# A change to a kernel

A Trainium2 kernel in raw Bass. Each change is traced through the code before it is run; then its result is given, and at the end why.

## The inputs

From the reference program:

~~~python
D_MODEL = 1024
BATCH = 1
SEQ = 512
DEPTH = 1
DEC_BATCH = 8
DEC_SEQ = 8
PAST_LEN = 4096
PAGE_SIZE = 128
EPS = 1e-6
D_FF = ((8 * D_MODEL // 3 + 127) // 128) * 128
GLA_WIDTH = D_MODEL // 2
GLA_HEADS = 4
GLA_DV = GLA_WIDTH // GLA_HEADS
GLA_DK = GLA_DV // 2
GLA_QK_WIDTH = GLA_HEADS * GLA_DK
GLA_GATE_RANK = 16
GLA_TAU = 16.0
GLA_CHUNK = 16
S5_WIDTH = D_MODEL - GLA_WIDTH
S5_P = 16
S5_GROUPS = S5_WIDTH // S5_P
S5_N = 64
S5_DT_MIN = 0.001
S5_DT_MAX = 0.1
MIX_WIDTH = GLA_WIDTH + S5_WIDTH
CROSS_HEADS = 4
CROSS_DH = D_MODEL // CROSS_HEADS
MEM_LEN = 256
IN_SIZES = (GLA_QK_WIDTH, GLA_QK_WIDTH, GLA_WIDTH, GLA_GATE_RANK, GLA_WIDTH, S5_WIDTH)
IN_WIDTH = sum(IN_SIZES)
SPLIT_POINTS = tuple(int(s) for s in np.cumsum(IN_SIZES)[:-1])
kernel_name = "hymba_gla_s5_macaron_decode_step"
~~~

The reference program's inputs, by name, type and shape:

~~~text
x_prompt: float32 [1, 512, 1024]
x_sample: float32 [8, 8, 1024]
state_gla: float32 [1, 8, 4, 64, 128]
state_s5_re: float32 [1, 8, 32, 64]
state_s5_im: float32 [1, 8, 32, 64]
cache_mem_k: float32 [1, 8, 256, 4, 256]
cache_mem_v: float32 [1, 8, 256, 4, 256]
mem_prompt: float32 [1, 256, 1024]
g_ffn1: float32 [1, 1024]
w_ffn1_gu: float32 [1, 1024, 5632]
w_ffn1_down: float32 [1, 2816, 1024]
g_mix: float32 [1, 1024]
w_in: float32 [1, 1024, 2064]
w_gla_gate: float32 [1, 16, 256]
b_gla_gate: float32 [1, 256]
g_gla_out: float32 [1, 128]
s5_lambda_re: float32 [1, 32, 64]
s5_lambda_im: float32 [1, 32, 64]
s5_log_dt: float32 [1, 32]
s5_b_re: float32 [1, 32, 64, 16]
s5_b_im: float32 [1, 32, 64, 16]
s5_c_re: float32 [1, 32, 16, 64]
s5_c_im: float32 [1, 32, 16, 64]
s5_d: float32 [1, 32, 16]
s5_w_glu: float32 [1, 32, 16, 16]
s5_b_glu: float32 [1, 32, 16]
w_out: float32 [1, 1024, 1024]
g_cross: float32 [1, 1024]
g_mem: float32 [1, 1024]
w_cq: float32 [1, 1024, 1024]
w_ckv: float32 [1, 1024, 2048]
w_co: float32 [1, 1024, 1024]
g_ffn2: float32 [1, 1024]
w_ffn2_gu: float32 [1, 1024, 5632]
w_ffn2_down: float32 [1, 2816, 1024]
g_final: float32 [1024]
~~~

## The kernel

This version passes the check below. Parts that the changes do not touch are left out, as marked.

~~~python
import math
from contextlib import ExitStack
import concourse.bass as bass
from concourse import mybir
F32 = mybir.dt.float32
F32R = mybir.dt.float32r
I32 = mybir.dt.int32
ALU = mybir.AluOpType
ACT = mybir.ActivationFunctionType
AX = mybir.AxisListType.X
P = 128
D = 1024
KD = D // P
TP, NB, BT = 512, 8, 8
TS = NB * BT
T = TP + TS
# ... lines 17 to 22 left out
H, DK, DV, RANK = 4, 64, 128, 16
# ... lines 24 to 31 left out
M = 256
CD = 256
# ... lines 34 to 38 left out
MW = 10752
C_ID, C_SCAN, C_MASK, C_CHUNK, C_BATCH = 0, P, P + T, P + T + 7 * CH, P + T + 7 * CH + C5P
C_END = C_BATCH + NB
G_FFN1, G_MIX, G_CROSS, G_FFN2, G_FINAL, G_MEM = range(6)
def hymba_kernel(nc, A, O, consts):
    with ExitStack() as ctx:
        def sb(name, shape, dt=F32):
            return ctx.enter_context(nc.sbuf_tensor(name, shape, dt))
# ... lines 47 to 50 left out
        def S(name):
            if name not in sems:
                sems[name] = ctx.enter_context(nc.semaphore(name))
            return sems[name]
        cst = sb("cst", [P, C_END])
        ident = cst[:, C_ID:C_ID + P]
# ... lines 57 to 65 left out
        Xs = alias("Xs", 2 * KD * T)
        xh = sb("xh", [P, KD, T], F32R)
        xl = sb("xl", [P, KD, T], F32R)
        Hs = alias("Hs", 2 * KD * T)
# ... lines 70 to 81 left out
        AR = sb("AR", [P, 16 * T + MW])
        PR = AR[:, 0:16 * T].rearrange("p (f t) -> p f t", t=T)
        MM = AR[:, 16 * T:16 * T + MW]
        def view(base, at, *dims):
            n = 1
            for d in dims:
                n *= d
            v = base[:, at:at + n]
            if len(dims) == 1:
                return v
            names = "abcd"[:len(dims)]
            return v.rearrange(f"p ({' '.join(names)}) -> p {' '.join(names)}",
                               **{k: d for k, d in zip(names[1:], dims[1:])})
        PS = ctx.enter_context(nc.psum_tensor("PS", [P, 8, 512], F32))
        def bank(b, *dims, at=0, rows=P):
            n = 1
            for d in dims:
                n *= d
            v = PS[0:rows, :, :].rearrange("p b n -> p (b n)")[:, b * 512 + at:b * 512 + at + n]
            if len(dims) == 1:
                return v
            names = "abcd"[:len(dims)]
            return v.rearrange(f"p ({' '.join(names)}) -> p {' '.join(names)}",
                               **{k: d for k, d in zip(names[1:], dims[1:])})
# ... lines 106 to 146 left out
        ktmp = AR[0:P5, 0:G * P5].rearrange("p (g q) -> p g q", g=G)
        nat = view(MM, 5120, 4, P)
        nat2 = view(MM, 5632, 4, P)
        x0n = view(MM, 6144, 2, P)
        x0sn = view(MM, 6400, 2, P)
        u2 = view(Xs, 0, G, C5)
        SF = Xs[:, 2304:6400]
# ... lines 154 to 157 left out
        SG = Xs[:, 6400:8704]
        XS = view(SG, 0, G, C5)
        keep5 = view(SG, 0, G, C5P)
        wglu = view(Xs, 8704, 4, P)
        zin_tmp = SF[:, 2048:4096]
        zT = view(SG, 0, 4, T)
        sig = view(Xs, 0, T)
        sog = view(Xs, 576, T)
        s1o = view(MM, 8448, 3, P)
        Snew = view(AR, 12 * T, 2, NB, DV)
        KVT = view(MM, 0, 16, M)
        KVN = view(MM, 4096, 2, 2 * D)
        mh = view(ARr, 8 * T, KD, M)
        ml = view(ARr, 16 * T + 4608, KD, M)
        mnat = view(AR, 0, 2, D)
# ... lines 173 to 185 stand in the diff
        yst = view(MM, NT * D, 3, NT)
        xin = view(MM, 0, NT, D)
        gnat = us[0:6 * KD, 0:P]
        groups = []
        def add(kind, src, nblk, K, row0, cols, **kw):
            n0 = sum(g["n"] for g in groups)
            groups.append(dict(kind=kind, src=src, n=nblk, K=K, row0=row0, cols=cols, n0=n0, **kw))
        def ffn(which):
            f0 = 0
            for i, nf in enumerate(FGROUPS):
                add("gu", A[f"w_ffn{which}_gu"], 2 * nf, KD, 0, (f0 * P, F + f0 * P, P), f0=f0 + (which - 1) * FT)
                add("down", A[f"w_ffn{which}_down"], KD, nf, f0 * P, (0, P, 2 * P),
                    norm=(1 if which == 1 else 4) if i == 2 else None, half=True)
                f0 += nf
        ffn(1)
        add("proj", A["w_in"], 8, KD, 0, (0, P, 2 * P), f0=0, first=True)
        add("proj", A["w_in"], 8, KD, 0, (D + RANK, D + RANK + P, 2 * P), f0=8)
        add("down", A["w_out"], KD, KD, 0, (0, P, 2 * P), norm=2, half=False)
        add("kv", A["w_ckv"], 16, KD, 0, (0, P, 2 * P))
        add("q", A["w_cq"], KD, KD, 0, (0, P, 2 * P))
        add("down", A["w_co"], KD, KD, 0, (0, P, 2 * P), norm=3, half=False)
        ffn(2)
        W_IN, W_OUT, KV, W_Q, W_O, FFN2 = 6, 8, 9, 10, 11, 12
        MIX = "WWWW" + 4 * "KKKW" + "KKKK"
        mix = [(groups[W_OUT if c == "W" else KV], MIX[:i].count(c)) for i, c in enumerate(MIX)]
        M0 = groups[W_OUT]["n0"]
# ... lines 212 to 215 left out
        kb_in = [S(f"kb_in{i}") for i in range(4)]
# ... lines 217 to 220 left out
        mm_done = S("mm_done")
        ps_free = S("ps_free")
# ... lines 223 to 225 left out
        ss, rt, r_ready = S("ss"), S("rt"), S("r_ready")
        g_scaled, g_act, u_scaled, hid, hid_hi, hid_lo = (S(n) for n in (
            "g_scaled", "g_act", "u_scaled", "hid", "hid_hi", "hid_lo"))
        gla_out, s5_out, kv_out = S("gla_out"), S("s5_out"), S("kv_out")
# ... lines 230 to 243 left out
        def _(e):
            def load_x(k):
                e.dma_start(xin[:, 0:4, k * P:(k + 2) * P],
                            A["x_prompt"][0, :, k * P:(k + 2) * P].rearrange("(n p) d -> p n d", p=P)).then_inc(kb_in[k // 2], 16)
            def parameters(i):
                with nc.allow_non_contiguous_dma(reason="16-column rows of w_in, small parameters"):
                    if i == 1:
                        for a in range(2):
                            e.dma_start(nat2[0:G, 0, a * 64:(a + 1) * 64], A["s5_lambda_re"][0]).then_inc(S("d_s5"), 16)
                            e.dma_start(nat2[0:G, 1, a * 64:(a + 1) * 64], A["s5_lambda_im"][0]).then_inc(S("d_s5"), 16)
                        e.dma_start(sm[:, 0, :], A["s5_log_dt"].broadcast_to([P, G])).then_inc(S("d_s5"), 16)
                    if 2 <= i <= 3:
# ... lines 256 to 259 left out
                        e.dma_start(nat[:, :, 64 * a:64 * a + 64],
                                    A[("s5_c_re", "s5_c_im")[a]][0].rearrange("(j g) p n -> (g p) j n", j=4)).then_inc(S("d_s5"), 16)
                    if i == 4:
                        e.dma_start(dd, A["s5_d"][0].rearrange("g p -> p g")).then_inc(S("d_s5"), 16)
# ... lines 264 to 267 left out
                    if i == 5:
                        e.dma_start(wzg, A["w_in"][0, :, D:D + RANK].rearrange("(k p) r -> p k r", p=P)).then_inc(S("wzg_in"), 16)
                        e.dma_start(wgate[0:RANK, :], A["w_gla_gate"][0]).then_inc(S("d_gla"), 16)
                        e.dma_start(bgate, A["b_gla_gate"][0].rearrange("(f p) -> p f", p=P)).then_inc(S("d_gla"), 16)
                        e.dma_start(ggla, A["g_gla_out"][0].rearrange("(p a) -> p a", a=1)).then_inc(S("d_gla"), 16)
                        e.dma_start(bglu, A["s5_b_glu"][0].rearrange("(j g) p -> (g p) j", j=4)).then_inc(S("glu_in"), 16)
# ... lines 274 to 282 left out
            e.dma_start(ident, consts[:, C_ID:C_ID + P]).then_inc(S("mem_in"), 16)
            e.dma_start(xin[0:TS, 4, :], A["x_sample"].rearrange("b t d -> (b t) d")).then_inc(s_x, 16)
            load_x(0)
            load(0)
            load_x(2)
            load_x(4)
            load(1)
            load_x(6)
            e.dma_start(cst[:, C_SCAN:C_BATCH], consts[:, C_SCAN:C_BATCH]).then_inc(S("cst_in"), 16)
            for a in (0, TS):
# ... lines 293 to 300 stand in the diff
                    e.wait_ge(S("zt_mm"), L5)
                    for f in range(2):
                        e.dma_start(S0[:, f, :, :], A["state_gla"][0, :, 2 * f:2 * f + 2].rearrange("b q d e -> (q d) b e")).then_inc(S("s0_in"), 16)
                    e.wait_ge(S("s1o_ok"), 1)
                    for a, nm in enumerate(("re", "im")):
                        for j in range(2):
                            e.dma_start(O[f"s5_{nm}_s"][0].rearrange("(j b) g n -> j (b g) n", j=2)[j],
                                        s1o[:, j, 64 * a:64 * a + 64]).then_inc(s5_out, 16)
                        e.dma_start(O[f"s5_{nm}_p"][0, 0], s1o[0:G, 2, 64 * a:64 * a + 64]).then_inc(s5_out, 16)
# ... lines 310 to 326 stand in the diff
                w = min(P, T - j * P)
                e.wait_ge(S("yo_a" if j % 2 else "yo_d"), j // 2 + 1)
                dst = O["y_p"][0, j * P:(j + 1) * P, :] if j < 4 else O["y_s"].rearrange("b t d -> (b t) d")
                e.dma_start(dst, yo[0:w, j, :]).then_inc(y_out, 16)
            e.wait_ge(y_out, 16 * NT)
        @block.gpsimd
        def _(e):
            e.memset(mean_d[:], 1.0 / D).then_inc(s_const, 1)
# ... lines 335 to 350 left out
            TTT, TSC = e.tensor_tensor, e.tensor_scalar
            def own(ins):
                mark(ins, "pool_own")
# ... lines 354 to 382 left out
            def s5_parameters():
# ... lines 384 to 437 left out
                for out, U, V, p_r, p_i, n, name in ((WT, Bb, BV, prr, pir, L5, "wt_ok"), (CA, cU, cV, pr, pi, L5 + 1, "ca_ok")):
# ... lines 439 to 448 left out
                    e.sem_inc(S(name), 1)
# ... lines 450 to 467 left out
                for w in (1, 2, 4, 8, 16, 32):
                    times(tc[:, :, w:2 * w], sg[:, :, w:2 * w], tc[:, :, 0:w], sg[:, :, 0:w], wide(cs, w), wide(sn, w),
                          view(AR, 0, G, w), view(AR, 2048, G, w))
                    if w < 32:
                        double()
                own(TSC(sg[64:128], sg[64:128], -1.0, None, ALU.mult))
                e.sem_inc(S("tables_ok"), 1)
# ... lines 475 to 477 left out
            e.wait_ge(mm_done, groups[W_IN]["n0"] + 2)
            e.memset(TT, 0.0).then_inc(S("tt_zero"), 1)
            e.wait_ge(mm_done, groups[W_OUT]["n0"] + 2)
# ... lines 481 to 484 left out
            e.wait_ge(ps_free, groups[W_OUT]["n0"] + 2)
            mark(TSC(PR[:, 0:2, :], PR[:, 0:2, :], DK ** -0.5, None, ALU.mult), "q_ok")
            e.wait_ge(S("scan_ok"), 1)
            mark(e.memset(XS[:, :, 0:1], 0.0), "xs_ends")
            mark(e.tensor_copy(XS[:, :, C5P:C5], x0.rearrange("p b g -> p g b")), "xs_ends")
            e.wait_ge(S("xs_ok"), 2)
            e.memset(SCp, 0.0).then_inc(S("sc_zero"), 1)
            e.memset(SCs, 0.0).then_inc(S("sc_zero"), 1)
# ... lines 493 to 506 stand in the diff
        @block.tensor
        def _(e):
            mark = Mark(e)
            def mm(out, lhsT, rhs, start=True, stop=True, **kw):
                return e.matmul(out, lhsT, rhs, start=start, stop=stop, **kw)
            def dense(n, par, K, xa, xb, width=TH, parts=2, ready=None, first_k=0, inside=None, each=None):
                e.wait_ge(w_lo, n + 3)
                e.wait_ge(ps_free, n + 1)
                last = None
                for i in range(K):
# ... lines 517 to 519 left out
                    for wi, (w, x) in enumerate(((wh, xa), (wh, xb), (wl, xa))):
                        for j in range(parts):
                            last = mm(bank(2 * par + j, width), w[:, par, k * P:(k + 1) * P],
# ... lines 523 to 528 left out
                last.then_inc(mm_done, 1)
            def dense_group(gi, xa, xb, ready=None, in_first=None, **kw):
                g = groups[gi]
# ... lines 532 to 551 left out
            e.transpose(bank(1, 6 * KD), gnat, ident[0:6 * KD, 0:6 * KD]).then_inc(S("lam_mm"), 1)
            e.wait_ge(s_x, 16)
            def turn_x(k):
                e.wait_ge(kb_in[k // 2], 16)
# ... lines 556 to 567 left out
            def s5_turn():
                e.wait_ge(S("d_s5"), 16 * 12)
                e.transpose(bank(4, G), nat2[0:G, 0, :], ident[0:G, 0:G])
                e.transpose(bank(4, G, at=G), nat2[0:G, 1, :], ident[0:G, 0:G]).then_inc(S("lam_mm"), 1)
# ... lines 572 to 619 left out
            e.wait_ge(ps_free, groups[W_OUT]["n0"] + 2)
# ... lines 621 to 670 left out
            e.transpose(bank(2, P, at=2 * P, rows=G), sm[:, 14, :], ident).then_inc(S("s1_mm"), 1)
# ... lines 672 to 809 left out
            def turn_memory(k):
                if k == 0:
                    e.wait_ge(S("mem_ok"), 2)
                    e.wait_ge(S("snew_ok"), NB)
                if k >= 2:
                    e.wait_ge(S("memx_lo"), k - 1)
                for j in range(2):
                    last = e.transpose(bank(4 + k % 2, P, at=j * P), mnat[:, j, k * P:(k + 1) * P], ident)
                last.then_inc(S("memt_mm"), 1)
            for n, (g, i) in enumerate(mix, M0):
                if g is groups[KV]:
                    dense(n, n % 2, KD, mh, ml, width=M, parts=1, ready=(S("memx_lo"), 0) if i == 0 else None)
                elif i == 0:
# ... lines 823 to 826 left out
            def turn_kv(r):
                if r >= 2:
                    e.wait_ge(S("nat_ok"), r - 1)
                for j in range(4):
                    last = e.transpose(bank(6 + r % 2, P, at=j * P), KVT[:, 4 * (r % 4) + j, (r // 4) * P:(r // 4 + 1) * P], ident)
                last.then_inc(S("nat_mm"), 1)
            n0 = groups[W_Q]["n0"]
            dense(n0, 0, KD, xh, xl, ready=(x_lo, 16), inside=(lambda: rms(2), KD - 3))
            e.wait_ge(ps_free, n0 + 2)
# ... lines 836 to 918 stand in the diff
            def turn_out(j, k0, k1):
                w = min(P, T - j * P)
                for k in range(k0, k1):
                    e.wait_ge(S("yy_ok"), k + 1)
                    last = e.transpose(bank(YB[j], P, at=k * P, rows=w), yy[:, k, j * P:j * P + w], ident)
                return last
# ... lines 925 to 928 left out
            e.wait_ge(ps_free, groups[-1]["n0"] + groups[-1]["n"] + 2)
            turn_out(2, 0, KD - 1)
            e.wait_ge(acc_ready, 8 * 5)
            for j in range(NT):
                last = mm(bank(2, 1, at=j), acc[:, j * P:(j + 1) * P], mean_d[:, 0:1])
# ... lines 934 to 940 left out
        def _(e):
            mark = Mark(e)
            def conv(n):
# ... lines 944 to 947 left out
                e.wait_ge(mm_done, n + 1)
                e.activation(wh[:, n % 2, 0:K * P], raw[:, n % 4, 0:K * P], ACT.Copy).then_inc(w_hi, 1)
# ... lines 950 to 959 left out
            def norm_in(m, i, par):
                e.wait_ge(acc_ready, i * 2 + (8 * m + par - 1))
                k = i * 2 + par
                if m < 4:
                    e.activation(chunk(xh, k), chunk(h, k), ACT.Copy,
                                 scale=gains[:, gain_of[m], bass.ds(k, 1)]).then_inc(x_hi, 1)
                e.activation(sq[:, par, :], chunk(h, k), ACT.Square).then_inc(sq_ready, 1)
                if m == 4:
                    e.activation(chunk(yy, k), chunk(h, k), ACT.Copy,
                                 scale=gains[:, G_FINAL, bass.ds(k, 1)]).then_inc(S("yy_ok"), 1)
            def rms(m):
                e.wait_ge(ss, m + 1)
                mark(e.activation(R[:], bank(4, T), ACT.Ln, bias=eps[:]), "act_own")
                e.activation(R[:], R[:], ACT.Exp, scale=-0.5).then_inc(rt, 1)
            def ffn(gi, m):
                for i in range(len(FGROUPS)):
                    g, d = groups[gi + 2 * i], groups[gi + 2 * i + 1]
                    def hidden(i, n, par, g=g):
# ... lines 978 to 980 left out
                        else:
                            e.wait_ge(hid, i + (g["f0"] + 1))
                            e.activation(chunk(yh, i), us[:], ACT.Copy).then_inc(hid_hi, 1)
                    def down(i, n, par, d=d):
                        if d["norm"] is not None:
                            e.wait_ge(ps_free, n + 3)
# ... lines 987 to 996 left out
            for k in range(KD):
                e.wait_ge(x_ev, k + 1)
                e.activation(xh[:, k, :], h[:, k, :], ACT.Copy, scale=gains[:, G_FFN1, k:k + 1]).then_inc(x_hi, 1)
# ... lines 1000 to 1007 left out
            for r in range(8):
                e.wait_ge(S("win_mm"), r + 1)
                e.activation(Win[:, 4 * r:4 * r + 4, :], bank(4 + r % 2, 4, P), ACT.Copy).then_inc(S("win_ok"), 1)
# ... lines 1011 to 1016 left out
            with nc.allow_non_contiguous_dma(reason="16 columns a row"):
                e.wait_ge(S("tt_zero"), 2)
                for gi in range(8):
                    e.dma_start(wglu[16 * gi:16 * gi + 16, :, 16 * gi:16 * gi + 16],
                                A["s5_w_glu"][0].rearrange("(j g) p q -> g p j q", j=4)[gi]).then_inc(S("glu_in"), 16)
            for s in range(0, L5, 2):
                e.wait_ge(S("ut_mm"), s + 1)
                e.activation(UT[:, :, s, :], bank(s % 4, G, P5, rows=C5), ACT.Copy).then_inc(S("ut_ok"), 1)
            for r in (1, 3):
                e.wait_ge(S("u2_mm"), r + 1)
                e.activation(u2[:, 7 * r:7 * r + 7, :], bank(r, 7, C5), ACT.Copy).then_inc(S("u2_a"), 1)
            for r in range(5):
# ... lines 1029 to 1033 left out
                for a in (0, 64):
                    e.activation(dw[64 - a:128 - a], d[a:a + 64, :, 0:C5P], ACT.Copy).then_inc(S("dw_ok"), 1)
# ... lines 1036 to 1039 left out
            for half in range(2):
                gg = slice(16 * half, 16 * half + 16)
                e.wait_ge(S("scan_ok"), 1)
                e.activation(zin[0:64, gg, :], zz[64:128, gg, :], ACT.Copy).then_inc(S("swap_a"), 1)
            e.wait_ge(S("s1_ok"), 1)
            e.wait_ge(S("swap_a"), 2)
            for r in range(8):
                e.wait_ge(S("y_mm"), r + 1)
                for t in range(2):
                    e.activation(Y2[:, 4 * t:4 * t + 4, 64 * r:64 * r + 64].rearrange("p t (g q) -> p g t q", g=4),
                                 bank(r, 4, L5, P5, rows=C5)[:, :, 4 * t:4 * t + 4, :], ACT.Gelu_apprx_tanh).then_inc(S("y_g"), 1)
            def decay(lv):
                TL = T if LEVELS[lv] <= 4 else TP
                e.wait_ge(S("rel_ok"), 2 * lv + 2)
                e.activation(E[lv % 2][:, :, 0:TL], E[lv % 2][:, :, 0:TL], ACT.Exp, scale=1.0 / TAU).then_inc(S("e_ok"), 1)
            e.wait_ge(S("ke_rel"), 2)
            e.activation(ke_rel, ke_rel, ACT.Exp, scale=1.0 / TAU).then_inc(S("ke_exp"), 1)
            decay(0)
            decay(1)
            e.activation(EB, zb, ACT.Exp, scale=1.0 / TAU).then_inc(S("eb_ok"), 1)
            for f in range(4):
# ... lines 1061 to 1063 left out
                e.activation(sig.rearrange("p (a t) -> p a t", a=2), PS[:, 2 * (f % 2):2 * (f % 2) + 2, 0:TH], ACT.Sigmoid,
                             bias=bglu[:, f:f + 1]).then_inc(S("sig_ok"), 1)
                e.wait_ge(S("so_ok"), f + 1)
                e.activation(yh[:, 4 + f, :], sog, ACT.Copy).then_inc(S("mix_hi"), 1)
            for j in range(NT):
                w = 2 * P if j < 4 else P
                e.wait_ge(S("ktok_mm"), j + 1)
                e.activation(ktok[:, j, 0:w], bank(7 - 4 * (j % 2), w), ACT.Copy).then_inc(S("ktok_ok"), 1)
# ... lines 1072 to 1086 left out
            e.activation(oroot, oroot, ACT.Exp, scale=-0.5).then_inc(S("ort"), 1)
            for hd in range(H):
                e.wait_ge(S("og_ok"), hd + 2)
                e.activation(yh[:, hd, :], og[:, hd, :], ACT.Copy).then_inc(S("mix_hi"), 1)
            e.dma_start(mnat, A["mem_prompt"][0].rearrange("(j p) d -> p j d", p=P)).then_inc(S("mem_in"), 16)
            def memory_squares():
# ... lines 1093 to 1095 left out
                e.activation(mst[:, 2:4], mst[:, 0:2], ACT.Sqrt, bias=eps[:], scale=1.0 / D).then_inc(S("mrt"), 1)
            def norm2(i, n, par):
                k = 2 * i + par
                if k == 0:
                    e.wait_ge(gla_out, 32)
                if k == 4:
                    e.wait_ge(S("snew_ok"), 2 * NB)
                    for f in range(2):
                        e.dma_start(O["gla_s"][0, :, 2 * f:2 * f + 2].rearrange("b q d e -> (q d) b e"),
                                    Snew[:, f, :, :]).then_inc(gla_out, 16)
                e.wait_ge(ps_free, n + 3)
# ... lines 1107 to 1109 left out
                if k == 2:
                    for q in range(KD):
                        e.wait_ge(S("memt_mm"), q + 1)
                        e.activation(mh[:, q, :], bank(4 + q % 2, M), ACT.Copy, scale=gains[:, G_MEM, q:q + 1]).then_inc(S("memx_hi"), 1)
            for n, (g, i) in enumerate(mix, M0):
                conv(n + 2)
                if g is groups[W_OUT]:
                    norm2(i // 2, n, i % 2)
            def keep_memory(i, n, par):
                if n == groups[W_Q]["n0"] + 2:
                    e.wait_ge(S("nat_ok"), 8)
                    for j in range(2):
                        for a, nm in enumerate(("mem_k", "mem_v")):
# ... lines 1123 to 1157 stand in the diff
            group(W_O, norm3)
            ffn(FFN2, 3)
            e.wait_ge(ss, 5)
            mark(e.activation(yst[:, 0, :], bank(2, NT), ACT.Ln, bias=eps[:]), "act_own")
            e.activation(yst[:, 0, :], yst[:, 0, :], ACT.Exp, scale=-0.5).then_inc(rt, 1)
            for j in (1, 3):
                e.wait_ge(S("yst_ok"), 1)
                e.wait_ge(S("y_tr"), j + 1)
# ... lines 1166 to 1171 stand in the diff
            TTT, TSC, STT, CP = e.tensor_tensor, e.tensor_scalar, e.scalar_tensor_tensor, e.tensor_copy
            def own(ins):
                mark(ins, "dve_own")
            def conv(n):
                if n >= len(blocks):
                    return
# ... lines 1178 to 1180 left out
            def group(gi, body, hook=None, after=None):
                g = groups[gi]
                for i in range(g["n"]):
                    n = g["n0"] + i
# ... lines 1185 to 1190 left out
                    e.wait_ge(mm_done, n + 3)
# ... lines 1192 to 1216 left out
            def down(g):
                def body(i, n, par):
                    k = i * 2 + par
                    hk = chunk(h, k)
                    STT(two(hk), halves(2 * par), 0.5 if g["half"] else 1.0, two(hk), ALU.mult, ALU.add).then_inc(ps_free, 1)
                return body
            def normed(g):
                def after(i, n, par):
                    e.wait_ge(ps_free, n + 3)
# ... lines 1226 to 1229 left out
            def ffn(gi, m):
                for i in range(len(FGROUPS)):
                    g = groups[gi + 2 * i]
                    def hidden(i, n, par, g=g):
                        if par == 0:
                            TTT(two(gs[:]), halves(0), two(R[:]), ALU.mult).then_inc(g_scaled, 1)
                            e.wait_ge(g_scaled, i + (g["f0"] + 1))
                            e.sem_inc(ps_free, 1)
                        else:
                            TTT(two(us[:]), halves(2), two(R[:]), ALU.mult).then_inc(ps_free, 1)
                            e.wait_ge(ps_free, n + 3)
# ... lines 1241 to 1266 left out
            e.sem_inc(w_lo, 2)
            e.sem_inc(mm_done, 2)
            e.sem_inc(ps_free, 2)
# ... lines 1270 to 1292 left out
            def proj(f0, scales):
                def body(i, n, par):
                    f = i * 2 + (f0 + par)
                    TTT(two(chunk(PR, f)), halves(2 * par), two(R[:]), ALU.mult).then_inc(ps_free, 1)
# ... lines 1297 to 1306 left out
            for s in range(1, L5, 2):
                e.wait_ge(S("ut_mm"), s + 1)
                CP(UT[:, :, s, :], bank(s % 4, G, P5, rows=C5)).then_inc(S("ut_v"), 1)
# ... lines 1310 to 1329 left out
            for half in range(2):
                gg = slice(16 * half, 16 * half + 16)
                own(CP(zin[64:128, gg], zz[0:64, gg]))
                e.wait_ge(S("swap_a"), half + 1)
# ... lines 1334 to 1337 left out
            e.sem_inc(S("s1_ok"), 1)
# ... lines 1339 to 1381 left out
            to_end(TP, T, BT).then_inc(S("ke_rel"), 1)
# ... lines 1383 to 1387 left out
            for j in range(NT):
                w = H * DV if j < 4 else 2 * DV
                e.wait_ge(S("vtok_mm"), j + 1)
                CP(vtok[:, j, 0:w], bank(j % 2, w)).then_inc(S("vtok_ok"), 1)
# ... lines 1392 to 1441 left out
            for i, B in enumerate((4, 0, 2, 1, 3)):
                e.wait_ge(S("o_mm"), (1, 2, 3, 4, 5)[i])
                n = part_of(B).stop - part_of(B).start
                CP(o_tok[:, part_of(B), :], bank(2 if B == 4 else 4 + B, n, DV)).then_inc(S("o_sb"), 1)
# ... lines 1446 to 1454 left out
            e.wait_ge(S("rs_ok"), H)
            e.wait_ge(S("ot_mm"), 1)
            STT(og[:, :, TP:T], bank(3, H, TS), ggla[:, 0:1], PR[:, 8:12, TP:T], ALU.mult, ALU.mult).then_inc(S("og_ok"), 1)
# ... lines 1458 to 1466 left out
            def sample_states(k):
                e.wait_ge(S("kvs_mm"), 1)
                f, b0 = k // 2, (k % 2) * 4
                for b in range(b0, b0 + 4):
                    t1 = TP + b * BT + BT - 1
                    STT(Snew[:, f, b, :], S0[:, f, b, :], EB[:, f, t1:t1 + 1],
                        PS[:, 4 + 2 * f + b // 4, (b % 4) * DV:(b % 4 + 1) * DV], ALU.mult, ALU.add).then_inc(S("snew_ok"), 1)
            def memory_scale():
# ... lines 1475 to 1477 left out
                for j in range(2):
                    mark(TSC(mnat[:, j, :], mnat[:, j, :], mst[:, 2 + j:3 + j], None, ALU.mult), "mem_ok")
            for n, (g, i) in enumerate(mix, M0):
                e.wait_ge(mm_done, n + 3)
                if g is groups[KV]:
                    CP(KVT[:, i, :], bank(2 * (n % 2), M)).then_inc(ps_free, 1)
                    conv(n + 2)
                    continue
                STT(two(h[:, i, :]), halves(2 * (n % 2)), 1.0, two(h[:, i, :]), ALU.mult, ALU.add).then_inc(ps_free, 1)
# ... lines 1487 to 1489 left out
                e.wait_ge(ps_free, n + 3)
# ... lines 1491 to 1493 left out
                if i == 2:
                    for k in range(KD):
                        e.wait_ge(S("memx_hi"), k + 1)
                        STT(ml[:, k, :], bank(4 + k % 2, M), gains[:, G_MEM, k:k + 1], mh[:, k, :].bitcast(F32),
                            ALU.mult, ALU.subtract).then_inc(S("memx_lo"), 1)
            def keep_memory(i, n, par):
                if n == groups[W_Q]["n0"]:
                    for r in range(8):
# ... lines 1502 to 1559 stand in the diff
            newton(yst[:, 0, :], bank(2, NT), yst[:, 1, :], "yst_ok")
            for j in (0, 2, 4):
                w = min(P, T - j * P)
                e.wait_ge(S("y_tr"), j + 1)
                mark(TSC(yo[0:w, j, :], bank(YB[j], D, rows=w), yst[0:w, 0, j:j + 1], None, ALU.mult), "yo_d")
_INS = ["x_prompt", "x_sample", "state_gla", "state_s5_re", "state_s5_im", "cache_mem_k", "cache_mem_v", "mem_prompt",
# ... lines 1566 to 1568 left out
_OUTS = [("y_p", (1, TP, D)), ("y_s", (NB, BT, D)), ("gla_p", (1, 1, H, DK, DV)), ("s5_re_p", (1, 1, G, N5)),
         ("s5_im_p", (1, 1, G, N5)), ("mem_k", (1, 1, M, H, CD)), ("mem_v", (1, 1, M, H, CD)),
         ("gla_s", (1, NB, H, DK, DV)), ("s5_re_s", (1, NB, G, N5)), ("s5_im_s", (1, NB, G, N5))]
def constants():
# ... lines 1573 to 1576 left out
    c[:, C_SCAN:C_SCAN + T] = np.where(t < TP, t % CH, t % BT) != 0
# ... lines 1578 to 1581 left out
    c[:, C_BATCH:C_BATCH + NB] = np.arange(P)[:, None] // BT == np.arange(NB)[None, :]
    return c
def kernel(**inputs):
# ... lines 1585 to 1589 left out
    arrays, A, O = {}, {}, {}
    for name in _INS:
        a = _np.ascontiguousarray(inputs[name])
        arrays[f"in_{name}"] = a
        A[name] = nc.dram_tensor(f"in_{name}", a.shape, _mybir.dt.from_np(a.dtype), kind="ExternalInput").ap()
# ... lines 1595 to 1597 left out
    for name, shape in _OUTS:
        O[name] = nc.dram_tensor(f"out_{name}", shape, _mybir.dt.float32, kind="ExternalOutput").ap()
# ... lines 1600 to 1602 left out
~~~

## The check

Each version is built for the chip and then run in the instruction-level simulator with its race detector on. The run must end, and the outputs must be finite and agree with the reference within bounds. A version can fail by a data race, a semaphore race, a deadlock, NaN or inf, wrong values, a read of memory that it has not written, or a refusal by the build. The simulator fills memory that was never written with NaN and refuses most reads of bytes that still belong to an earlier tile.

## Change 1, to the kernel above

~~~diff
--- before.py
+++ after.py
@@ -173,13 +173,21 @@
         msq = view(Xs, 8192, D)
         qT = PR[:, 0:8, :]
         PT = view(AR, 8 * T, H, 2, TP)
-        KB = [view(Xs, 4096, 2, D), view(Xs, 6144, 2, D), view(MM, 0, 2, D), view(MM, 2048, 2, D)]
-        KBT = view(MM, 8192, KD, M)
+        KB = [view(Hs, 2048 * i, 2, D) for i in range(4)]
+        KB += [view(Xs, 4096, 2, D), view(Xs, 6144, 2, D), KB[0], KB[1]]
+        VB = [KB[2], KB[3], KB[4], KB[5], view(MM, 0, 2, D), view(MM, 2048, 2, D), view(AR, 2048, 2, D), KB[4]]
+        KBT = [[view(Hs, 8192, 2, M), view(Hs, 8704, 2, M), view(AR, 8704, 2, M), view(MM, 10240, 2, M)],
+               [view(Xs, 2048 + 512 * i, 2, M) for i in range(4)]]
         pp = view(Xs, 0, H, M)
         att = view(Xs, 1024, 16)
         os = view(Xs, 1040, 2, M)
-        qz = view(Xs, 2048, KD, NB, 4 * BT)
-        PTz = view(MM, 4096, 2, H, NB, 4 * BT)
+        attd = view(Xs, 1552, 16)
+        ppd = view(Xs, 8192, 2, M)
+        qz = view(MM, 8192, KD, NB, 4 * BT)
+        PTz = view(AR, 0, 2, H, NB, 4 * BT)
+        ROWS = dict(prompt=(1, 2, 4, 5), decode=(3, 6))
+        EXPS = dict(prompt=(4, 8, 12, 17), decode=(13, 18))
+        TURNS = dict(prompt=(1, 2, 3, 5), decode=(4, 6))
         yy = PR[:, 0:8, :]
         YB = (4, 6, 0, 4, 6)
         yo = view(MM, 0, NT, D)
@@ -293,8 +301,16 @@
                 e.dma_start(cst[a:a + TS, C_BATCH:C_END], consts[0:TS, C_BATCH:C_END]).then_inc(S("cst_in"), 16)
             load(2)
             load(3)
+            def load_cache(n):
+                if n >= 4:
+                    e.wait_ge(kb_in[n % 4], 16 * (n // 4 + 1))
+                kv_src = A["cache_mem_k" if n < NB else "cache_mem_v"][0, n % NB]
+                e.dma_start((KB + VB)[n], kv_src.rearrange("(j p) h d -> p j (h d)", p=P)).then_inc(kb_in[n % 4], 16)
             for n in range(4, groups[W_O]["n0"] + 4):
                 load(n)
+                if n > groups[W_Q]["n0"] and (n - groups[W_Q]["n0"]) % 2 and n < groups[W_O]["n0"]:
+                    e.wait_ge(mm_done, M0 + MIX.rindex("W") + 3)
+                    load_cache((n - groups[W_Q]["n0"]) // 2)
                 if n % 2:
                     parameters((n - 3) // 2)
                 if n == groups[W_OUT]["n0"] + 5:
@@ -310,17 +326,20 @@
                     e.wait_ge(S("st_ok"), 2 * NCH)
                     for f in range(2):
                         e.dma_start(O["gla_p"][0, 0, 2 * f:2 * f + 2].rearrange("q d e -> (q d) e"), Sall[:, f, NCH, :]).then_inc(gla_out, 16)
-            for n in range(2 * NB):
-                if n < 2:
+            for n in range(4, 2 * NB):
+                if n == 4:
                     e.wait_ge(mm_done, groups[W_O]["n0"] + 2)
-                elif n < 4:
+                elif n in (6, 7):
+                    e.wait_ge(S("kbt_mm"), 4 * (n - 6) + 4)
+                elif 8 <= n < 12:
+                    e.wait_ge(S("kbt_mm"), 4 * (n - 6) + 4)
+                elif n == 12:
                     e.wait_ge(S("s_mm"), 4)
-                elif n < 4 + NB:
-                    e.wait_ge(S("kbt_mm"), 2 * (n - 4) + 2)
-                else:
-                    e.wait_ge(S("pvs_mm"), n - 4 - NB + 1)
-                kv_src = A["cache_mem_k" if n < NB else "cache_mem_v"][0, n % NB]
-                e.dma_start(KB[n % 4], kv_src.rearrange("(j p) h d -> p j (h d)", p=P)).then_inc(kb_in[n % 4], 16)
+                elif n == 14:
+                    e.wait_ge(S("qz_ok"), 4)
+                elif n == 15:
+                    e.wait_ge(S("pvs_mm"), 3)
+                load_cache(n)
             for n in range(groups[W_O]["n0"] + 4, len(blocks)):
                 load(n)
             for n, j in enumerate((0, 1, 2, 3, 4)):
@@ -493,14 +512,14 @@
             e.wait_ge(S("s1_mm"), 1)
             e.memset(QM, 0.0).then_inc(S("sc_zero"), 1)
             sums(2)
-            e.wait_ge(mm_done, groups[W_O]["n0"] + 2)
-            mark(e.memset(qz, 0.0), "qz_own")
+            e.wait_ge(mm_done, groups[W_Q]["n0"] + 2)
+            own(e.memset(qz, 0.0))
             e.wait_ge(ps_free, groups[W_O]["n0"] + 2)
             for c in range(4):
                 e.tensor_copy(qz[:, :, c::4, BT * c:BT * c + BT],
                               qT[:, :, TP:T].rearrange("p f (b t) -> p f b t", b=NB)[:, :, c::4, :]).then_inc(S("qz_ok"), 1)
-            e.wait_ge(S("pv_mm"), 8)
-            e.wait_ge(kv_out, 64)
+            e.wait_ge(S("qz_ok"), 4)
+            e.wait_ge(S("s_mm"), 4)
             e.memset(PTz, 0.0).then_inc(S("ptz_zero"), 1)
             sums(3)
             sums(4)
@@ -836,83 +855,112 @@
             dense(n0 + 1, 1, KD, xh, xl, each=turn_kv)
             for i in range(2, groups[W_Q]["n"]):
                 dense(n0 + i, i % 2, KD, xh, xl)
-            e.wait_ge(ps_free, groups[W_O]["n0"] + 2)
             def prompt_scores(j):
+                if j:
+                    e.wait_ge(S("exp_ok"), EXPS["prompt"][j - 1])
+                else:
+                    e.wait_ge(ps_free, groups[W_O]["n0"] + 2)
                 for hd in range(H):
                     for f in range(2):
-                        last = mm(bank(4 * (1 - j % 2), M, at=hd * M), qT[:, 2 * hd + f, j * P:(j + 1) * P],
+                        last = mm(bank(0, M, at=hd * M), qT[:, 2 * hd + f, j * P:(j + 1) * P],
                                   KVT[:, 2 * hd + f, :], start=f == 0, stop=f == 1)
                 last.then_inc(S("s_mm"), 1)
-            prompt_scores(0)
-            for j in range(4):
-                if j < 3:
-                    if j:
-                        e.wait_ge(S("p_ok"), j)
-                    prompt_scores(j + 1)
-                e.wait_ge(S("p_ok"), j + 1)
+            def prompt_turn(j):
+                e.wait_ge(S("p_ok"), ROWS["prompt"][j])
                 if j:
-                    e.wait_ge(S("pt_ok"), j)
+                    e.wait_ge(S("pt_ok"), TURNS["prompt"][j] - 1)
                 for hd in range(H):
                     for f in range(2):
-                        last = e.transpose(bank(6, P, at=(2 * hd + f) * P), pp[:, hd, f * P:(f + 1) * P], ident)
+                        last = e.transpose(bank(2, P, at=(2 * hd + f) * P), pp[:, hd, f * P:(f + 1) * P], ident)
                 last.then_inc(S("pt_mm"), 1)
-            e.wait_ge(S("pt_ok"), 4)
-            for f in range(8):
+            def prompt_values(f):
                 if f >= 2:
                     e.wait_ge(S("pv_lo"), f - 1)
+                else:
+                    e.wait_ge(S("pt_ok"), TURNS["prompt"][3])
                 for j in range(2):
                     last = mm(bank(4 + f % 2, TP), KVN[:, j, D + f * P:D + (f + 1) * P], PT[:, f // 2, j, :],
                               start=j == 0, stop=j == 1)
                 last.then_inc(S("pv_mm"), 1)
-            def turn_keys(b, half):
-                if b:
-                    e.wait_ge(S(("kbt_a", "kbt_v")[half]), b)
-                for f in range(4 * half, 4 * half + 4):
-                    for j in range(2):
-                        last = e.transpose(bank(0, P, at=f * M + j * P), KB[b % 4][:, j, f * P:(f + 1) * P], ident)
-                last.then_inc(S("kbt_mm"), 1)
-            def turn_probs(c):
-                e.wait_ge(S("p_ok"), 5 + c)
+            def turn_keys(b):
+                e.wait_ge(kb_in[b % 4], 16 * (b // 4 + 2))
+                for hd in range(H):
+                    q = 4 * b + hd
+                    if q >= 3:
+                        e.wait_ge(S(("kbt_a", "kbt_v")[(q - 3) % 2]), (q - 3) // 2 + 1)
+                    for f in range(2):
+                        for j in range(2):
+                            at = hd * CD + f * P
+                            last = e.transpose(bank(4 + q % 3, P, at=f * M + j * P), KB[b][:, j, at:at + P], ident)
+                    last.then_inc(S("kbt_mm"), 1)
+            def decode_scores(b):
+                if b == 0:
+                    e.wait_ge(S("qz_ok"), 4)
+                e.wait_ge(S("kbt_a"), 2 * b + 2)
+                e.wait_ge(S("kbt_v"), 2 * b + 2)
+                for f in range(2):
+                    for hd in range(H):
+                        last = mm(PS[32 * hd:32 * hd + 32, 7, (b // 4) * M:(b // 4 + 1) * M], qz[:, 2 * hd + f, b, :],
+                                  KBT[b % 2][hd][:, f, :], start=(b % 4 == 0 and f == 0), stop=(b % 4 == 3 and f == 1),
+                                  skip_group_check=True)
+                last.then_inc(S("ssm_mm"), 1)
+            def decode_turn(c):
+                e.wait_ge(S("p_ok"), ROWS["decode"][c])
+                e.wait_ge(S("pt_ok"), TURNS["decode"][c] - 1)
                 for j in range(2):
-                    last = e.transpose(bank(4 + c, P, at=j * P), pp[:, c, j * P:(j + 1) * P], ident)
+                    last = e.transpose(bank(2, P, at=j * P), ppd[:, c, j * P:(j + 1) * P], ident)
                 last.then_inc(S("pt_mm"), 1)
-            e.wait_ge(S("pv_lo"), 8)
-            e.wait_ge(kb_in[0], 32)
-            turn_keys(0, 0)
-            turn_keys(0, 1)
-            e.wait_ge(S("qz_ok"), 4)
-            for b in range(NB):
-                for half in range(2):
-                    e.wait_ge(S(("kbt_a", "kbt_v")[half]), b + 1)
-                    for hd in (2 * half, 2 * half + 1):
-                        for f in range(2):
-                            last = mm(PS[32 * hd:32 * hd + 32, 6 + b // 4, 0:M], qz[:, 2 * hd + f, b, :],
-                                      KBT[:, 2 * hd + f, :], start=(b % 4 == 0 and f == 0), stop=(b % 4 == 3 and f == 1),
-                                      skip_group_check=True)
-                    last.then_inc(S("ssm_mm"), 1)
-                    if b + 1 < NB:
-                        if half == 0:
-                            e.wait_ge(kb_in[(b + 1) % 4], 16 * ((b + 1) // 4 + 2))
-                        turn_keys(b + 1, half)
-                    elif half == 0:
-                        turn_probs(0)
-            for c in range(2):
-                if c:
-                    turn_probs(1)
-                e.wait_ge(S("pt_ok"), 5 + c)
+            def decode_values(c):
+                e.wait_ge(S("pt_ok"), TURNS["decode"][c])
                 for b in range(4 * c, 4 * c + 4):
                     e.wait_ge(kb_in[b % 4], 16 * (b // 4 + 4))
-                    for hd in range(H):
-                        for j in range(2):
+                    for j in range(2):
+                        for hd in range(H):
                             last = mm(PS[32 * hd:32 * hd + 32, c, 0:CD], PTz[:, j, hd, b, :],
-                                      KB[b % 4][:, j, hd * CD:(hd + 1) * CD], start=(b % 4 == 0 and j == 0),
+                                      VB[b][:, j, hd * CD:(hd + 1) * CD], start=(b % 4 == 0 and j == 0),
                                       stop=(b % 4 == 3 and j == 1), skip_group_check=True)
                     last.then_inc(S("pvs_mm"), 1)
-            for c in range(2):
+            def decode_out_turn(c):
                 e.wait_ge(S("os_ok"), c + 1)
                 for f in range(2):
                     last = e.transpose(bank(2 + c, P, at=f * P), os[:, c, f * P:(f + 1) * P], ident)
                 last.then_inc(S("ost_mm"), 1)
+            turn_keys(0)
+            prompt_scores(0)
+            turn_keys(1)
+            decode_scores(0)
+            turn_keys(2)
+            decode_scores(1)
+            prompt_scores(1)
+            prompt_turn(0)
+            turn_keys(3)
+            decode_scores(2)
+            turn_keys(4)
+            decode_scores(3)
+            prompt_scores(2)
+            prompt_turn(1)
+            turn_keys(5)
+            decode_scores(4)
+            turn_keys(6)
+            decode_scores(5)
+            prompt_scores(3)
+            prompt_turn(2)
+            decode_turn(0)
+            turn_keys(7)
+            decode_scores(6)
+            decode_scores(7)
+            prompt_turn(3)
+            decode_values(0)
+            for f in range(4):
+                prompt_values(f)
+            decode_turn(1)
+            for f in range(4, 6):
+                prompt_values(f)
+            decode_values(1)
+            decode_out_turn(0)
+            for f in range(6, 8):
+                prompt_values(f)
+            decode_out_turn(1)
             e.wait_ge(S("pvs_lo"), 2)
             dense_group(W_O, yh, yl)
             ffn_pe(FFN2, 3)
@@ -1123,35 +1171,54 @@
                             e.dma_start(O[nm][0, 0, j * P:(j + 1) * P].rearrange("m h d -> m (h d)"),
                                         KVN[:, j, a * D:(a + 1) * D]).then_inc(kv_out, 16)
             group(W_Q, keep_memory, hook=lambda: rms(2))
-            def softmax(r, w):
-                e.wait_ge(S("mx_ok"), r + 1)
+            def softmax(r):
+                e.wait_ge(S("mx_ok"), ROWS["prompt"][r])
                 if r:
-                    e.wait_ge(S("pt_mm"), r)
+                    e.wait_ge(S("pt_mm"), TURNS["prompt"][r - 1])
                 for hd in range(H):
-                    e.activation(pp[0:w, hd, :], bank(4 * (1 - r % 2), H, M, rows=w)[:, hd, :], ACT.Exp, bias=att[0:w, 4 + hd:5 + hd],
-                                 scale=CD ** -0.5, accum_out=att[0:w, 8 + hd:9 + hd]).then_inc(S("exp_ok"), 1)
+                    e.activation(pp[:, hd, :], bank(0, H, M)[:, hd, :], ACT.Exp, bias=att[:, 4 + hd:5 + hd],
+                                 scale=CD ** -0.5, accum_out=att[:, 8 + hd:9 + hd]).then_inc(S("exp_ok"), 1)
             def softmax_decode(c):
-                e.wait_ge(S("mx_ok"), 5 + c)
-                e.activation(pp[:, c, :], bank(6 + c, M), ACT.Exp, bias=att[:, 4 + c:5 + c],
-                             scale=CD ** -0.5, accum_out=att[:, 8 + c:9 + c]).then_inc(S("exp_ok"), 1)
-            for r in range(4):
-                softmax(r, P)
-            for f in range(8):
+                e.wait_ge(S("mx_ok"), ROWS["decode"][c])
+                e.activation(ppd[:, c, :], bank(7, M, at=c * M), ACT.Exp, bias=attd[:, 4 + c:5 + c],
+                             scale=CD ** -0.5, accum_out=attd[:, 8 + c:9 + c]).then_inc(S("exp_ok"), 1)
+            def keep_keys(b):
+                if b >= 2:
+                    e.wait_ge(S("ssm_mm"), b - 1)
+                for hd in (0, 2):
+                    q = 4 * b + hd
+                    e.wait_ge(S("kbt_mm"), q + 1)
+                    e.activation(KBT[b % 2][hd].rearrange("p f m -> p (f m)"), bank(4 + q % 3, 512), ACT.Copy).then_inc(S("kbt_a"), 1)
+            def values_high(f):
+                if f == 0:
+                    e.wait_ge(S("pvs_mm"), 4)
                 e.wait_ge(S("pv_mm"), f + 1)
                 e.activation(yh[:, f, 0:TP], bank(4 + f % 2, TP), ACT.Copy).then_inc(S("pv_hi"), 1)
-            e.wait_ge(kv_out, 64)
-            for b in range(NB):
-                e.wait_ge(S("kbt_mm"), 2 * b + 1)
-                if b:
-                    e.wait_ge(S("ssm_mm"), 2 * b - 1)
-                e.activation(KBT[:, 0:4, :].rearrange("p f m -> p (f m)"), bank(0, 1024), ACT.Copy).then_inc(S("kbt_a"), 1)
-                if b == 5:
-                    softmax_decode(0)
+            e.wait_ge(gla_out, 64)
+            keep_keys(0)
+            softmax(0)
+            keep_keys(1)
+            keep_keys(2)
+            softmax(1)
+            keep_keys(3)
+            keep_keys(4)
+            softmax(2)
+            softmax_decode(0)
+            keep_keys(5)
+            keep_keys(6)
+            softmax(3)
+            keep_keys(7)
             softmax_decode(1)
-            for c in range(2):
+            for f in range(6):
+                values_high(f)
+            def decode_high(c):
                 e.wait_ge(S("ost_mm"), c + 1)
                 e.activation(yh[:, :, TP + 32 * c:TP + 32 * c + 32].rearrange("p (h f) t -> p f h t", f=2),
                              bank(2 + c, 2, H, 32), ACT.Copy).then_inc(S("pvs_hi"), 1)
+            decode_high(0)
+            values_high(6)
+            values_high(7)
+            decode_high(1)
             def norm3(i, n, par):
                 e.wait_ge(ps_free, n + 3)
                 norm_in(3, i, par)
@@ -1166,6 +1233,7 @@
                 e.activation(yo[:, j, :], bank(YB[j], D), ACT.Copy, scale=yst[:, 0, j:j + 1]).then_inc(S("yo_a"), 1)
             e.wait_ge(s5_out, 16 * 6)
             e.wait_ge(gla_out, 64)
+            e.wait_ge(kv_out, 64)
         @block.vector
         def _(e):
             mark = Mark(e)
@@ -1502,58 +1570,88 @@
                         e.wait_ge(S("nat_mm"), r + 1)
                         mark(CP(KVN[:, r // 4, (r % 4) * 512:(r % 4 + 1) * 512], bank(6 + r % 2, 512)), "nat_ok")
             group(W_Q, proj(0, False), hook=lambda: rms(2), after=keep_memory)
-            def softmax(r, w):
+            def prompt_max(r):
                 e.wait_ge(S("s_mm"), r + 1)
-                own(e.tensor_reduce(att[0:w, 0:4], bank(4 * (1 - r % 2), H, M, rows=w), AX, ALU.max))
-                mark(TSC(att[0:w, 4:8], att[0:w, 0:4], -(CD ** -0.5), None, ALU.mult), "mx_ok")
-                e.wait_ge(S("exp_ok"), H * (r + 1))
-                own(e.reciprocal(att[0:w, 12:16], att[0:w, 8:12]))
+                own(e.tensor_reduce(att[:, 0:4], bank(0, H, M), AX, ALU.max))
+                mark(TSC(att[:, 4:8], att[:, 0:4], -(CD ** -0.5), None, ALU.mult), "mx_ok")
+            def prompt_probs(r):
+                e.wait_ge(S("exp_ok"), EXPS["prompt"][r])
+                own(e.reciprocal(att[:, 12:16], att[:, 8:12]))
                 for hd in range(H):
-                    own(TSC(pp[0:w, hd, :], pp[0:w, hd, :], att[0:w, 12 + hd:13 + hd], None, ALU.mult))
+                    own(TSC(pp[:, hd, :], pp[:, hd, :], att[:, 12 + hd:13 + hd], None, ALU.mult))
                 e.sem_inc(S("p_ok"), 1)
-                e.wait_ge(S("pt_mm"), r + 1)
-            e.wait_ge(gla_out, 64)
-            for r in range(4):
-                softmax(r, P)
-                mark(CP(PT[:, :, :, r * P:(r + 1) * P].rearrange("p h j t -> p (h j) t"), bank(6, 8, P)), "pt_ok")
-            for f in range(8):
+            def prompt_turned(r):
+                e.wait_ge(S("pt_mm"), TURNS["prompt"][r])
+                mark(CP(PT[:, :, :, r * P:(r + 1) * P].rearrange("p h j t -> p (h j) t"), bank(2, 8, P)), "pt_ok")
+            def decode_max(c):
+                e.wait_ge(S("ssm_mm"), 4 * (c + 1))
+                own(e.tensor_reduce(attd[:, c:c + 1], bank(7, M, at=c * M), AX, ALU.max))
+                mark(TSC(attd[:, 4 + c:5 + c], attd[:, c:c + 1], -(CD ** -0.5), None, ALU.mult), "mx_ok")
+            def decode_probs(c):
+                e.wait_ge(S("exp_ok"), EXPS["decode"][c])
+                own(e.reciprocal(attd[:, 12 + c:13 + c], attd[:, 8 + c:9 + c]))
+                mark(TSC(ppd[:, c, :], ppd[:, c, :], attd[:, 12 + c:13 + c], None, ALU.mult), "p_ok")
+            def decode_turned(c):
+                e.wait_ge(S("pt_mm"), TURNS["decode"][c])
+                e.wait_ge(S("ptz_zero"), 1)
+                for q in range(4):
+                    own(CP(PTz[:, :, :, 4 * c + q, BT * q:BT * q + BT], bank(2, 2, H, 4, BT)[:, :, :, q, :]))
+                e.sem_inc(S("pt_ok"), 1)
+            def keep_keys(b):
+                if b >= 2:
+                    e.wait_ge(S("ssm_mm"), b - 1)
+                for hd in (1, 3):
+                    q = 4 * b + hd
+                    e.wait_ge(S("kbt_mm"), q + 1)
+                    CP(KBT[b % 2][hd].rearrange("p f m -> p (f m)"), bank(4 + q % 3, 512)).then_inc(S("kbt_v"), 1)
+            def values_low(f):
                 e.wait_ge(S("pv_hi"), f + 1)
                 mark(TTT(yl[:, f, 0:TP], bank(4 + f % 2, TP), yh[:, f, 0:TP].bitcast(F32), ALU.subtract), "pv_lo")
-            def decode_max(c):
-                e.wait_ge(S("ssm_mm"), 8 * (c + 1))
-                own(e.tensor_reduce(att[:, c:c + 1], bank(6 + c, M), AX, ALU.max))
-                mark(TSC(att[:, 4 + c:5 + c], att[:, c:c + 1], -(CD ** -0.5), None, ALU.mult), "mx_ok")
-            def decode_probs(c):
-                e.wait_ge(S("exp_ok"), 4 * H + c + 1)
-                own(e.reciprocal(att[:, 12 + c:13 + c], att[:, 8 + c:9 + c]))
-                mark(TSC(pp[:, c, :], pp[:, c, :], att[:, 12 + c:13 + c], None, ALU.mult), "p_ok")
-            def decode_turned(c):
-                e.wait_ge(S("pt_mm"), 5 + c)
-                e.wait_ge(S("ptz_zero"), 1)
-                for q in range(4):
-                    own(CP(PTz[:, :, :, 4 * c + q, BT * q:BT * q + BT], bank(4 + c, 2, H, 4, BT)[:, :, :, q, :]))
-                e.sem_inc(S("pt_ok"), 1)
-            for b in range(NB):
-                e.wait_ge(S("kbt_mm"), 2 * b + 2)
-                if b:
-                    e.wait_ge(S("ssm_mm"), 2 * b)
-                mark(CP(KBT[:, 4:8, :].rearrange("p f m -> p (f m)"), bank(2, 1024)), "kbt_v")
-                if b == 4:
-                    decode_max(0)
-                if b == 6:
-                    decode_probs(0)
-            decode_turned(0)
-            decode_max(1)
-            decode_probs(1)
-            decode_turned(1)
-            for c in range(2):
+            def decode_out(c):
                 e.wait_ge(S("pvs_mm"), 4 * (c + 1))
                 mark(CP(os[:, c, :], bank(c, M)), "os_ok")
-            for c in range(2):
+            def decode_low(c):
                 e.wait_ge(S("pvs_hi"), c + 1)
                 tt = slice(TP + 32 * c, TP + 32 * c + 32)
                 mark(TTT(yl[:, :, tt].rearrange("p (h f) t -> p f h t", f=2), bank(2 + c, 2, H, 32),
                          yh[:, :, tt].bitcast(F32).rearrange("p (h f) t -> p f h t", f=2), ALU.subtract), "pvs_lo")
+            e.wait_ge(gla_out, 64)
+            keep_keys(0)
+            prompt_max(0)
+            keep_keys(1)
+            prompt_probs(0)
+            keep_keys(2)
+            prompt_max(1)
+            prompt_turned(0)
+            keep_keys(3)
+            prompt_probs(1)
+            keep_keys(4)
+            decode_max(0)
+            prompt_max(2)
+            prompt_turned(1)
+            keep_keys(5)
+            decode_probs(0)
+            prompt_probs(2)
+            keep_keys(6)
+            prompt_max(3)
+            prompt_turned(2)
+            decode_turned(0)
+            keep_keys(7)
+            prompt_probs(3)
+            prompt_turned(3)
+            decode_max(1)
+            decode_probs(1)
+            decode_out(0)
+            for f in range(4):
+                values_low(f)
+            decode_turned(1)
+            for f in range(4, 6):
+                values_low(f)
+            decode_out(1)
+            decode_low(0)
+            for f in range(6, 8):
+                values_low(f)
+            decode_low(1)
             down_group(W_O)
             ffn(FFN2, 3)
             e.wait_ge(rt, 5)
~~~

### Trace

**Step 1. Hunks in order.**
- Views: KB/VB now spread over Hs, Xs, MM and AR. KBT is doubled. New `attd` and `ppd`. qz moves to MM 8192, PTz to AR 0. Tables ROWS, EXPS and TURNS are added.
- Sync: `load_cache` 0..3 runs inside the W_Q weight loop. Loads 4..15 get new waits (`kbt_mm`, `s_mm`, `qz_ok`, `pvs_mm`).
- Pool: the qz memset comes earlier. The PTz memset waits on `qz_ok` and `s_mm`, no longer on `pv_mm` and `kv_out`.
- Tensor: prompt and decode attention are interleaved. Scores use banks 0-1, turns 2-3, keys 4-6, decode scores 7.
- Scalar: same interleave. The early `kv_out` wait becomes `gla_out`, and `kv_out, 64` moves to the stream's end.
- Vector: same interleave.

**Step 2. Extents (columns).** Xs and Hs are 2·8·576 = 9216 each.
- Hs: KB0..3 fill 0..8192, KBT[0][0..1] fill 8192..9216.
- Xs: pp 0..1024, att ..1040, os ..1552, attd ..1568, KBT[1] 2048..4096, KB4 and KB5 ..8192, ppd ..8704.
- AR: PTz 0..2048, VB6 2048..4096, PT 4608..8704, KBT[0][2] 8704..9216.
- MM: VB4 and VB5 0..4096, KVN 4096..8192, qz 8192..10240, KBT[0][3] 10240..10752 = MW.

All fit, with no simultaneous overlap inside one list except qT (AR 0..4608) and KVT (MM 0..4096), taken up in step 3.

**Step 3. Cache loads.** Load n≥4 waits for `16 * (n // 4 + 1)`. `load_x` gives each `kb_in` 16 first, so that value means load n-4 has landed.
- n=0..3 wait `mm_done` M0+19+3, the last W_OUT block, so yh/yl are free.
- n=4 waits for all of W_Q, so Xs is free.
- n=6 overwrites KB0 after `kbt_mm` 4, n=8 KB2 after 12, n=10 KB4 after 20, n=11 KB5 after 24. Each is the final transpose of that key.
- n=12 overwrites KVT after `s_mm` 4. n=14 overwrites qT after `s_mm` 4 and `qz_ok` 4. n=15 overwrites VB2 after `pvs_mm` 3, which is batch 2.

PE waits 16·(b//4+2) and 16·(b//4+4) match these loads.

**Step 4. Counters.**
- `mx_ok` in Vector order: prompt0, prompt1, decode0, prompt2, prompt3, decode1, giving 1,2,3,4,5,6. ROWS (1,2,4,5)/(3,6) matches; `p_ok` has the same order.
- `exp_ok`: 4, 8, 12, 13, 17, 18, which is EXPS.
- `pt_mm` and `pt_ok`: turn0, 1, 2, decode0, turn3, decode1, which is TURNS.

**Step 5. Can the interleave deadlock?** `turn_keys(0)` q=3 needs `kbt_a` 1, from `keep_keys(0)`. `turn_keys(1)` q=7 needs `kbt_a` 3, behind `softmax(0)`, which needs `s_mm` 1, issued earlier on PE. In the middle, `turn_keys(5)` q=23 needs `kbt_a` 11, behind `softmax(2)` and `softmax_decode(0)`. Their `s_mm` 3, `ssm_mm` 4 and `pt_mm` 2 are all earlier on PE. Last, `turn_keys(7)` q=31 needs `kbt_a` 15, behind `softmax(3)`, with `s_mm` 4 and `pt_mm` 3 already issued. The tail, `prompt_values(6)`, needs `pv_lo` 5, which precedes `decode_out(1)` on Vector. No cycle appears.

**Step 6. Bank 7 is shared by both decode halves. Can `decode_scores(4)` collide with reads of half 0?** PE first passes `kbt_a` 11 in `turn_keys(5)`. Scalar issues that copy after `softmax_decode(0)`, whose `mx_ok` 3 follows the Vector reduction. Scalar is strict FIFO, so both reads precede the new writes. The start at b=4 clears bits of the bank and quadrant, as the Trainium skill's PSUM page states, but half 0 is finished and its data stays.

**Step 7. Other banks.** Banks 4-6 rotate with q-3 evacuated, and the parity selects the right counter. `prompt_scores(j)` follows the previous exps. Bank 2 turns follow `pt_ok`. `decode_values(0)` in bank 0 follows `p_ok` 5. `turn_keys(0)` runs before the final `ps_free` wait, but its bank 6 was emptied by `keep_memory` before block W_Q+1 was evacuated, and later dense calls waited on that.

**Step 8. SBUF reuse.** KBT[b%2] is rewritten after `ssm_mm` b-1. KBT[0][2] overlaps Snew (AR 6912..8960), closed by `gla_out` 64 on both writers. Values VB0 and VB1 sit under yh/yl, closed by `values_high` waiting `pvs_mm` 4. `prompt_max` rewrites att only after the previous `exp_ok`.

**Step 9. The removed `kv_out` waits.** In W_Q, Scalar issues `e.dma_start(O[nm]..., KVN[:, j, a * D:(a + 1) * D]).then_inc(kv_out, 16)`, four DMAs reading MM 4096..8192. PTz formerly lay there, so Pool waited `kv_out` 64, and Vector inherited the order through `ptz_zero`. Scalar waited too. PTz has left, but does anything else write there? `yo = view(MM, 0, NT, D)` covers MM 0..5120, and `yst` begins at MM 5120. So `yo[0:w, 4, :]` (Vector, MM 4096..5120) overwrites KVN j=0, a=0, and `yst[:, 0, :]` (Scalar) overwrites the start of j=0, a=1. The only remaining printed wait is `e.wait_ge(kv_out, 64)`, after Scalar's last yo write and after both yst writes.

**Step 10. Does another path order them?** PE only reads KVN. `gla_out`, `kb_in` and `y_out` belong to other DMAs, none of them issued on Scalar's queue after these. The skill's DMA page names the completion semaphore as the ordering available. Scalar issuing both the DMA and the yst write gives issue order only. In time, a whole FFN lies between, so the bytes would very likely be correct; the lack of an edge remains.

**Step 11. Counter-evidence.** s1o (MM 8448..8832) is also read by DMAs whose printed wait is Scalar's final one, and that range was overwritten in the passing code by KBT. Whether an omitted line orders it cannot be told, so it lowers certainty without closing step 10.

**Step 12. Weighing.** Counters, banks and load slots hold, and values should be right. The fault found is KVN's outgoing DMA against the late yst and yo writes, with no ordering left in the printed lines. The forecast is a data race reported on MM near column 5120 or 4096. The doubt is an unseen wait.

Verdict before the run: it fails with a data race (chance of passing: 41 in 100).

### Result

The version failed with a data race.

~~~text
RaceCondition: Single-core race (core 0)
WRITE(AR) without proper synchronization with prior op READ(AR) that updates kv_out to 32, but this WRITE only waited on kv_out >= 0. The prior op is SDMA packets on HWDGE queue of Activation (qActDynamicHW) engines 0,1,2,3,4,5,6,7,8,9,10,11,12,13,14,15 (#26 on engine 0).
Prior Instruction I-12690 : ACT DMACopy out=[dt.float32@out_mem_v_set:[[1024, 128], [1, 1024]]] in=[dt.float32@AR_set+14336:[[19968, 128], [1, 1024]]] queue=qActDynamicHW mode=Copy oob_is_err=True cce_op=AluOpType.bypass single_packet=False ant_dge_precooked=True  update:S[kv_out]+=16
Current Instruction I-13174 : ACT Activation wait:S[ss]>=5 out=[dt.float32@AR_set+14336:[[19968, 128], [1, 5]]] in=[dt.float32@PS_set+1024:[[4096, 128], [1, 5]], dt.float32@eps_set:[[1, 128], [1, 1]], 1, 0] func=ActivationFunctionType.Ln  update:S[act_own]++1
~~~

## Trying a fix

Step 9 found this. `AR_set+14336` is MM 5120 (9216 + 5120), where I-12690 reads `KVN` for `mem_v` and sets `kv_out` to 32; I-13174 is the `Ln` write of `yst`, with `kv_out >= 0`. Scalar needs the count before `yst`; `rt` then orders Vector's `yo[0:w, 4, :]`.

~~~diff
--- before.py
+++ after.py
@@ -1225,4 +1225,5 @@
             group(W_O, norm3)
             ffn(FFN2, 3)
+            e.wait_ge(kv_out, 64)
             e.wait_ge(ss, 5)
             mark(e.activation(yst[:, 0, :], bank(2, NT), ACT.Ln, bias=eps[:]), "act_own")
@@ -1234,5 +1235,4 @@
             e.wait_ge(s5_out, 16 * 6)
             e.wait_ge(gla_out, 64)
-            e.wait_ge(kv_out, 64)
         @block.vector
         def _(e):
~~~

All four `KVN` transfers end before Scalar writes `yst`, and Vector's `e.wait_ge(rt, 5)` carries that order to its `yst` and `yo` writes. The DMAs are issued earlier in Scalar's own stream and complete by themselves, so 64 is reachable without a cycle. Earlier instructions seem already clear, since the report falls near the end of the kernel. What remains is a hidden fault in the last output writes, or wrong values, which the race report could have masked. Chance of passing: 88 in 100.

The patched version passed the check.

The pass confirms that a completion wait ahead of the `yst` writes closes the reported race and can be reached. It does not show values on a chip, where the patched version was not run. The patch cures the fault and gives up no part of the change: the transfers may still overlap `W_O` and the second FFN. Dropping the wait at the stream's end removed only a redundant line; neither hunk ran alone.

## Why change 1 failed

The rule is that an engine's write over the source of a DMA issued by Scalar or sync must follow, directly or through other waits, a wait on that DMA's full completion count, or on that of a later DMA of the same queue and the same SDMA engines (Scalar issues none here); the Trainium skill's DMA page names the completion semaphore as the ordering available. Before the change, Scalar's `e.wait_ge(kv_out, 64)` stood ahead of its key copies, and Pool had one before the `PTz` memset.

On a chip the order is equally absent, since the DMA page names the completion semaphore as the ordering an author has. A whole FFN separates read and write, so damage is unlikely there; not run.

The trace in hindsight. The forecast was right, and by the real cause. Step 9 decided it, and step 10 holds.

Step 8 says of KBT[0][2] "closed by `gla_out` 64 on both writers". That buffer has one writer, Scalar, in `keep_keys` at hd 2; Vector's wait guards `PT`, which also overlaps `Snew`. The yh/yl overlap in step 8 rests on left-out lines.

Step 9's second overlap, Vector's `yo[0:w, 4, :]` at MM 4096..5120, was not named by the message. The patched version orders it: Scalar's moved wait precedes the Exp that raises `rt`, and Vector waits `rt` 5. The patched version's pass settles step 11's doubt on `s1o` for the simulator only.

To carry over. When a buffer moves and its guarding wait is removed or postponed, list every later view over the old bytes, here `yst` and `yo` over `KVN`, and check that each writer still follows the outgoing DMA's completion.
